# A change to a kernel

A Trainium2 kernel in Tile for eight cores. Each change is traced through the code before it is run; then its result is given, and at the end why.

## The inputs

From the reference program:

~~~python
D_MODEL = 1024
BATCH = 1
SEQ = 1024
DEPTH = 2
CHUNK = 64
HEAD_DIM = 64
A_Q_HEADS = 8
A_KV_HEADS = 2
A_WINDOW = 128
A_WINDOW_CHUNKS = A_WINDOW // CHUNK
B_HEADS = 8
SB_BLOCK = 128
C_HEADS = 16
C_LEFT_CHUNKS = 8
C_REL_CLIP = 256
C_REL_SIZE = (CHUNK - 1) + C_REL_CLIP + 1
T5_BUCKETS = 32
T5_MAX_DIST = 128
N_GROUPS = 4
EXPERTS_PER_GROUP = 8
N_EXPERTS = N_GROUPS * EXPERTS_PER_GROUP
D_EXPERT = 512
MOE_TOP_K = 2
MOE_BLOCK = 128
DEEPNORM_ALPHA = (2 * DEPTH) ** 0.25
DEEPNORM_BETA = (8 * DEPTH) ** -0.25
LN_EPS = 1e-5
NEG_INF = -1e30
N_EVEN = (DEPTH + 1) // 2
N_ODD = DEPTH // 2
A_Q_W = A_Q_HEADS * HEAD_DIM
A_KV_W = A_KV_HEADS * HEAD_DIM
B_W = B_HEADS * HEAD_DIM
AB_SPLIT_SIZES = (A_Q_W, A_KV_W, A_KV_W, B_W, B_W, B_W)
AB_IN = sum(AB_SPLIT_SIZES)
AB_OUT = A_Q_W + B_W
C_W = C_HEADS * HEAD_DIM
kernel_name = "hybrid_swa_stickbreak_chunkattn_hmoe"
_drawn_inputs = setup_float32
def setup_float32(seed: int = 0) -> dict:
    key = jax.random.key(0)
    ks = jax.random.split(key, 18)
    f32 = jnp.float32
    nrm = lambda k, shape, sc: jax.random.normal(k, shape, f32) * sc
    return {
        "x": nrm(ks[0], (BATCH, SEQ, D_MODEL), 1.0),
        "ab_w_in": nrm(ks[1], (N_EVEN, D_MODEL, AB_IN), D_MODEL ** -0.5),
        "ab_w_out": nrm(ks[2], (N_EVEN, AB_OUT, D_MODEL), AB_OUT ** -0.5 * DEEPNORM_BETA),
        "ab_sinks": nrm(ks[3], (N_EVEN, A_Q_HEADS), 0.5),
        "t5_bias": nrm(ks[4], (T5_BUCKETS, A_Q_HEADS), 0.5),
        "c_w_in": nrm(ks[5], (N_ODD, D_MODEL, 3 * C_W), D_MODEL ** -0.5),
        "c_w_out": nrm(ks[6], (N_ODD, C_W, D_MODEL), C_W ** -0.5 * DEEPNORM_BETA),
        "c_rel_bias": nrm(ks[7], (N_ODD, C_HEADS, C_REL_SIZE), 0.5),
        "ln_gain": 1.0 + nrm(ks[8], (DEPTH, 2, D_MODEL), 0.02),
        "ln_bias": nrm(ks[9], (DEPTH, 2, D_MODEL), 0.02),
        "moe_w_group": nrm(ks[10], (DEPTH, D_MODEL, N_GROUPS), D_MODEL ** -0.5),
        "moe_b_group": nrm(ks[11], (DEPTH, N_GROUPS), 0.01),
        "moe_w_router": nrm(ks[12], (DEPTH, N_GROUPS, D_MODEL, EXPERTS_PER_GROUP), D_MODEL ** -0.5),
        "moe_b_router": nrm(ks[13], (DEPTH, N_GROUPS, EXPERTS_PER_GROUP), 0.01),
        "moe_w_gate": nrm(ks[14], (DEPTH, N_EXPERTS, D_MODEL, D_EXPERT), D_MODEL ** -0.5),
        "moe_w_up": nrm(ks[15], (DEPTH, N_EXPERTS, D_MODEL, D_EXPERT), D_MODEL ** -0.5),
        "moe_w_down": nrm(ks[16], (DEPTH, N_EXPERTS, D_EXPERT, D_MODEL), D_EXPERT ** -0.5 * DEEPNORM_BETA),
    }
def setup_float32(seed=0):
    import zlib
    import numpy as np
    out = dict(_drawn_inputs(seed))
    spreads = {}
    factors = {'ab_sinks': 25.416,
     'c_rel_bias': 2.957,
     'moe_b_group': 17.033,
     'moe_b_router': 7.258,
     't5_bias': 2.956}
    for name, (base, spread) in spreads.items():
        noise = np.random.default_rng([zlib.crc32(name.encode()), seed]).standard_normal(out[name].shape)
        drawn = base * np.exp(spread * noise) if base else spread * noise
        out[name] = jnp.asarray(drawn.astype(out[name].dtype))
    for name, factor in factors.items():
        out[name] = (out[name] * factor).astype(out[name].dtype)
    return out
def setup_inputs():
    return {k: jnp.asarray(v).astype(jnp.bfloat16) for k, v in setup_float32(0).items()}
~~~

## The kernel

This version passes the check below. Parts that the changes do not touch are left out, as marked.

~~~python
import numpy as np
import ml_dtypes
import concourse.bass as bass
import concourse.tile as tile
from concourse import mybir
from concourse.libnrt import (
    TRN2_NUM_CORES_PER_NODE as NODE,
    PhysicalAddress,
    get_dma_mask_from_physical,
    logical_to_physical_core_id,
)
from concourse.kernels.custom_comms.mesh import (
    tile_mesh_alltoall_device,
    tile_mesh_einops_device,
)
ACT = mybir.ActivationFunctionType
ALU = mybir.AluOpType
AX = mybir.AxisListType
BF = mybir.dt.bfloat16
F32 = mybir.dt.float32
F16 = mybir.dt.float16
U32 = mybir.dt.uint32
RG = [list(range(8))]
NEG = -1e30
ALPHA = float((2 * 2) ** 0.25)
EPS = 1e-5
IA = 1.0 / ALPHA
C = 24
NE = 4
M = NE * C
def input_shard_spec():
    return {}
def _t5_bucket(rel):
    nb, max_exact = 16, 8
    ret = np.where(rel > 0, nb, 0)
    n = np.abs(rel)
    nf = np.maximum(n, 1).astype(np.float32)
    large = max_exact + (
        np.log(nf / np.float32(max_exact)) / np.float32(np.log(128 / max_exact)) * np.float32(nb - max_exact)
    ).astype(np.int32)
    large = np.minimum(large, nb - 1)
    return ret + np.where(n < max_exact, n, large)
def _constants():
    p = np.arange(128)
    ident = np.eye(128)
    tri = -(p[:, None] >= p[None, :]).astype(np.float32)
    nones = -np.ones((128, 128))
    upper = (p[:, None] < p[None, :]).astype(np.float32)
    anti = (p[:, None] + p[None, :] == 127).astype(np.float32)
    onehot = np.zeros((128, 384))
    r = np.arange(383)
    onehot[_t5_bucket(r - 255), r] = 1.0
    return np.concatenate([ident, tri, nones, upper, anti, onehot], axis=1).astype(ml_dtypes.bfloat16)
def kernel(tc, ins, outs):
    nc = tc.nc
# ... lines 56 to 58 left out
    def enter(guard):
        obj = guard.__enter__()
        ctx.append(guard)
        return obj
    const = enter(tc.sbuf_pool(name="const", bufs=1))
    wpool = enter(tc.sbuf_pool(name="wpool", bufs=2))
    pools = [wpool, wpool]
    keep = enter(tc.sbuf_pool(name="keep", bufs=1))
    psum1 = enter(tc.psum_pool(name="psum1", bufs=2))
    wide = [None]
    def open_wide(name):
        wide[0] = tc.psum_pool(name=name, bufs=1)
        return wide[0].__enter__()
    def close_wide():
        wide[0].__exit__(None, None, None)
    psum = [open_wide("wide0")]
    def pbank(shape, dtype=F32, name="pbank"):
        return psum1.tile(shape, dtype, name=name, tag="b1", bufs=2)
    def pbig(shape, dtype=F32, name="pbig"):
        return psum[0].tile(shape, dtype, name=name, tag="big", bufs=3)
    def after(inst, *others):
        for o in others:
            tc.add_manual_dep(
                inst.ins,
                o.ins.name,
                mybir.DependencyInfo(mybir.DependencyClass.Sync, mybir.DependencyReason.DATA),
                reason="bulk loads behind the small ones",
            )
    def act_set(name, pin=True):
        ins_ = nc.scalar.preload_act_table_set(name)
        if pin:
            tc.keep_in_program_order(ins_)
        return ins_
    def warm(n, scratch=None):
        if scratch is None:
            scratch = pbank([128, 512], name="warm")[:]
        for _ in range(n):
            nc.tensor.matmul(scratch, lhsT=zero[:, 0:128], rhs=zero[:], start=True, stop=True, skip_group_check=True)
    zero = const.tile([128, 512], BF, name="zero")
# ... lines 98 to 100 left out
    fence = []
    def evac(dst, src, scale=None):
        flip[0] ^= 1
        if flip[0]:
            if scale is None:
                nc.vector.tensor_copy(dst, src)
            else:
                nc.vector.tensor_scalar_mul(dst, src, scale)
        elif scale is None:
            nc.scalar.copy(dst, src)
        else:
            nc.scalar.mul(dst, src, scale)
    cst = const.tile([128, 1024], BF, name="cst")
    table = nc.inline_tensor(_constants(), name="cst_table")
    def load_constants(lo, hi):
        nc.sync.dma_start(out=cst[:, lo:hi], in_=table[:, lo:hi])
    load_constants(0, 128)
    ident, tri, nones, upper, anti = (cst[:, i * 128 : (i + 1) * 128] for i in range(5))
    oh5 = cst[0:32, 640 : 640 + 383]
    dram = enter(tc.tile_pool(name="dram", bufs=1, space=bass.MemoryType.DRAM))
    ph0 = tc.sbuf_pool(name="ph0", bufs=1)
    p0 = ph0.__enter__()
    wo = p0.tile([128, 8, 1024], BF, name="wo")
    qkA = p0.tile([64, 8, 2, 128], BF, name="qkA")
    qkB = p0.tile([128, 8, 2, 128], BF, name="qkB")
    v = p0.tile([128, 8, 128], BF, name="v")
    yT = p0.tile([128, 1024], BF, name="yT")
    outer0 = p0
    ph0a = tc.sbuf_pool(name="ph0a", bufs=1)
    p0 = ph0a.__enter__()
    xT = p0.tile([128, 8, 128], BF, name="xT")
    sendA = p0.tile([64, 8, 2, 128], BF, name="sendA")
    sendB = p0.tile([128, 8, 2, 128], BF, name="sendB")
    sendV = p0.tile([128, 8, 128], BF, name="sendV")
    w_ab = ins["ab_w_in"][0].rearrange("(t p) n -> p t n", p=128)
    t5c = const.tile([32, 1], BF, name="t5c")
    nc.scalar.dma_start(out=t5c[:], in_=ins["t5_bias"][:, bass.ds(pid, 1)])
    sink = const.tile([128, 1], BF, name="sink")
    nc.scalar.dma_start(out=sink[:], in_=ins["ab_sinks"][0:1, bass.ds(pid, 1)].partition_broadcast(128))
    xown = const.tile([128, 1024], BF, name="xown")
    nc.sync.dma_start(out=xown[:], in_=x_in[0, bass.ds(pid * 128, 128), :])
    def load_wab(name, lo, n):
        t = p0.tile([128, 8, n], BF, name=name)
        nc.sync.dma_start(out=t[:], in_=w_ab[:, :, lo : lo + n])
        return t
# ... lines 146 to 150 left out
    w_qa = p0.tile([128, 8, 512], BF, name="w_qa")
    rel = const.tile([128, 2, 3], BF, name="rel")
    nc.vector.memset(rel[64:128, :, 2], 0.0)
    for h in range(2):
        for kt in range(3):
            n = 128 if kt < 2 else 64
            nc.gpsimd.dma_start(
                out=rel[0:n, h, kt : kt + 1],
                in_=ins["c_rel_bias"][0, bass.ds(pid * 2 + h, 1), kt * 128 : kt * 128 + n].rearrange("o n -> n o"),
            )
    def before(block):
        nc.gpsimd.affine_select(
            out=block, in_=block, pattern=[[1, 128]], compare_op=ALU.is_gt, fill=0.0, base=0, channel_multiplier=-1
        )
    t5b = const.tile([32, 128], BF, name="t5b")
    nc.gpsimd.tensor_copy(t5b[:], t5c[:].to_broadcast([32, 128]))
    sinkf = const.tile([128, 1], F32, name="sinkf")
    nc.gpsimd.tensor_copy(sinkf[:], sink[:])
    wr = const.tile([128, 2, 8, 40], BF, name="wr")
    rb = const.tile([1, 2, 40], BF, name="rb")
    ones1 = const.tile([1, 128], BF, name="ones1")
# ... lines 172 to 190 left out
    nhalf = const.tile([128, 1], F32, name="nhalf")
    nc.vector.memset(nhalf[:], -0.5)
    iota = const.tile([128, 8 * M], F16, name="iota")
# ... lines 194 to 196 left out
    def load_ln(l, *behind, names=("ln_gain", "ln_bias")):
        for nm in names:
            lnt[nm] = keep.tile([128, 2, 1024], BF, name=nm)
            dma = nc.sync.dma_start(
                out=lnt[nm][:].rearrange("p k n -> p (k n)"),
                in_=ins[nm][l : l + 1].rearrange("o k n -> o (k n)").partition_broadcast(128),
            )
            after(dma, *behind)
    last_load = []
    def expert_weights(nm, l, e):
        return ins[nm][l, bass.ds(e, 1)].rearrange("o (t p) f -> p (o t) f", p=128)
    def load_weights(l, experts, *behind, parts=3):
        tiles = []
        last_load.clear()
        for e in experts:
            g = pools[e // 2].tile([128, 8, 512], BF, name="wg", tag="wg")
            u = pools[e // 2].tile([128, 8, 512], BF, name="wu", tag="wu")
            d = pools[e // 2].tile([128, 4, 1024], BF, name="wd", tag="wd")
            tiles.append((g, u, d))
            load_parts(l, e, tiles[-1], (0, 1, 2)[:parts], *behind)
        return tiles
    def load_parts(l, e, tiles, which, *behind):
        for k in which:
            nm = ("moe_w_gate", "moe_w_up", "moe_w_down")[k]
            dma = nc.sync.dma_start(out=tiles[k][:], in_=expert_weights(nm, l, e * 8 + pid))
            after(dma, *behind)
            last_load.append(dma)
    def load_wc(j, *behind):
        tag = ("wg", "wu", "wd")[j % 3]
        t = wpool.tile([128, 4, 1024] if tag == "wd" else [128, 8, 512], BF, name=tag, tag=tag)
        view = t[:].rearrange("p a b -> p (a b)").rearrange("p (t n) -> p t n", n=512)
        col = (1024, 1536, 0, 512, 2048, 2560)[j]
        dma = nc.sync.dma_start(out=view, in_=w_c[:, :, col : col + 512])
        after(dma, *behind)
        last_load.append(dma)
        wc1.append(view)
    def toeplitz(name, vec, width, n):
        buf = dram.tile([128, width], BF, name=name + "_d")
        nc.sync.dma_start(out=buf[:], in_=vec)
        res = const.tile([128, n], BF, name=name)
        b = buf[:]
        src = bass.AP(b.tensor, b.offset + 127, [[width - 1, 128], [1, n]])
        fence.append(nc.sync.dma_start(out=res[:], in_=src))
        return res
    qdone = [None]
    def transposed_heads(w, cols, dst, which, scale=None, ps=None):
        if ps is None:
            ps = pbank([128, 4, 128], name="heads")
        for j in range(cols // 128):
            for d in range(8):
                nc.tensor.matmul(
                    ps[:, j, :], lhsT=w[:, d, j * 128 : (j + 1) * 128], rhs=xT[:, d, :], start=d == 0, stop=d == 7
                )
        out_ = dst.rearrange("p (j o) k t -> p o j k t", o=2)
        done = []
        for o in range(2):
            a, b = out_[:, o, :, which], ps[64 * o : 64 * o + 64]
            if o == 0:
                if scale is None:
                    done.append(nc.scalar.copy(a, b))
                else:
                    done.append(nc.scalar.mul(a, b, scale))
            elif scale is None:
                done.append(nc.vector.tensor_copy(a, b))
            else:
                done.append(nc.vector.tensor_scalar_mul(a, b, scale))
        return done
    def project_kva():
        psk, psv = (pbig([128, 1024], name=n)[:, 0:128] for n in ("ka", "va"))
        for d in range(8):
            nc.tensor.matmul(psk, lhsT=w_kva[:, d, 0:128], rhs=xT[:, d, :], start=d == 0, stop=d == 7)
        for d in range(8):
            nc.tensor.matmul(psv, lhsT=xT[:, d, :], rhs=w_kva[:, d, 128:256], start=d == 0, stop=d == 7)
        for h in range(2):
# ... lines 271 to 273 left out
            )
            nc.scalar.copy(
                sendV[:, four, 0:64], psv[:, 64 * h : 64 * h + 64].unsqueeze(1).to_broadcast([128, 4, 64])
            )
    def project_vb():
        ps = pbank([128, 8, 64], name="vb")
        for d in range(8):
            nc.tensor.matmul(
                ps[:].rearrange("p s n -> p (s n)"), lhsT=xT[:, d, :], rhs=w_vb[:, d, :], start=d == 0, stop=d == 7
            )
        nc.vector.tensor_copy(sendV[:, :, 64:128], ps[:])
    def bias_a():
        pv = pbig([128, 1024], name="pv")[:, 0:383]
        nc.tensor.matmul(pv, lhsT=t5b[:], rhs=oh5, start=True, stop=True)
        vec5 = p0.tile([128, 383], BF, name="vec5")
        nc.vector.tensor_copy(vec5[:], pv)
        biasA = toeplitz("biasA", vec5[:], 383, 256)
        return biasA
# ... lines 292 to 295 left out
    relb = keep.tile([128, 2, 3, 128], BF, name="relb")
    def bias_vectors():
        after(nc.gpsimd.tensor_copy(relb[:], rel[:].unsqueeze(3).to_broadcast([128, 2, 3, 128])), weighed[0])
    def bias_c():
        for h in range(2):
            vecc = keep.tile([128, 767], BF, name=f"vecc{h}")
            pv2 = pbank([128, 320])
            for kt in range(3):
                n = 128 if kt < 2 else 64
                r0 = 702 - 128 * kt - (n - 1) - 383
                nc.tensor.matmul(
# ... lines 307 to 312 left out
    with tc.manual_schedule(engines={mybir.EngineType.PE, mybir.EngineType.DVE, mybir.EngineType.Activation}):
        warm(7)
        pt = pbank([128, 8, 128], BF, name="pt")
        for d in range(8):
            nc.tensor.transpose(pt[:, d, :], xown[:, d * 128 : (d + 1) * 128], ident)
        nc.vector.tensor_copy(xT[:], pt[:])
        warm(8, pbig([128, 1024], name="warm")[:, 0:512])
        transposed_heads(w_kb, 512, sendB[64:128], 1)
        warm(6, pbig([128, 1024], name="warm")[:, 0:512])
        sent = transposed_heads(w_qb, 512, sendB[64:128], 0, 0.125)
        tile_mesh_alltoall_device(
# ... lines 324 to 329 left out
        after(nc.sync.dma_start(out=w_qa[:], in_=w_ab[:, :, 0:512]), *sent)
        project_kva()
        act_set("softplus", False)
        biasA = bias_a()
        warm(5, pbig([128, 1024], name="warm")[:, 0:512])
        project_vb()
        tile_mesh_alltoall_device(tc, v[:], sendV[:], replica_groups=RG, stream="v")
    weights = []
    def load_wo(k, *behind):
        dma = nc.sync.dma_start(
            out=wo[64 * k : 64 * k + 64, :, :],
            in_=ins["ab_w_out"][0, 512 * k : 512 * k + 512, :].rearrange("(r p) n -> p r n", p=64),
        )
        after(dma, *behind)
    def load_rest(*behind):
        load_wo(1, *behind)
        load_router(0, *behind)
        weights.extend(load_weights(0, (0,), *behind, parts=2))
    ph0b = tc.sbuf_pool(name="ph0b", bufs=1)
    p0 = ph0b.__enter__()
    zs = []
    def slot_of(kb):
        return 1 + (kb + 1) % 2 if weighing and kb > 2 else kb % 3
    weighing = []
    def scores_b(kb, between=()):
        W = 1024 - 128 * kb
        while len(zs) < 3:
            zs.append(pbig([128, 1024], name=f"z{len(zs)}"))
        z = zs[slot_of(kb)]
        pieces = [(a, min(512, W - a)) for a in range(0, W, 512)]
# ... lines 360 to 376 left out
    def b_softplus(kb, between=()):
        W = 1024 - 128 * kb
        scores_b(kb, between)
        z = zs[slot_of(kb)]
        s = p0.tile([128, W], BF, name=f"sp{kb}")
# ... lines 382 to 384 left out
        if kb < 7:
            tail = p0.tile([128, W - 128], BF, name=f"tail{kb}")
# ... lines 387 to 390 left out
    def b_weights(kb):
        W = 1024 - 128 * kb
# ... lines 393 to 411 left out
        w = p0.tile([128, W], BF, name=f"wB{kb}")
# ... lines 413 to 429 left out
    mx = p0.tile([128, 8], F32, name="mx")
    nmx = p0.tile([128, 8], F32, name="nmx")
    sums = p0.tile([128, 8], F32, name="sums")
    esk = p0.tile([128, 8], F32, name="esk")
    pA = p0.tile([128, 8, 256], BF, name="pA")
    def a_scores(ps, i, j):
        lo = 0 if i else 128
        nc.tensor.matmul(
            ps[:, j, lo:256],
            lhsT=qkA[:, i, 0, :],
            rhs=qkA[:, i - 1 + lo // 128 : i + 1, 1, :],
            start=j == 0,
            stop=j == 1,
            skip_group_check=True,
        )
    def a_bias(ps, i2):
        sA = p0.tile([128, 2, 256], F32, name="sA", tag="sA", bufs=3)
        s2 = slice(2 * i2, 2 * i2 + 2)
        for j in range(2):
            i = 2 * i2 + j
            lo = 0 if i else 128
            if i == 0:
                nc.gpsimd.memset(sA[:, 0, 0:128], NEG)
# ... lines 453 to 458 left out
    def a_exp(ps, i2):
# ... lines 460 to 466 left out
        nc.vector.tensor_add(sums[:, s2], sums[:, s2], esk[:, s2])
        nc.vector.reciprocal(sums[:, s2], sums[:, s2])
        for j in range(2):
            i = 2 * i2 + j
            nc.vector.tensor_scalar_mul(pA[:, i, :], pA[:, i, :], sums[:, i : i + 1])
    def a_transpose(i4):
        pt = pbank([128, 4, 2, 128], BF, name="ptA")
        for j in range(4):
            i = 4 * i4 + j
            for k in range(2):
                nc.tensor.transpose(pt[:, j, k, :], pA[:, i, k * 128 : (k + 1) * 128], ident)
        ptS = p0.tile([128, 4, 2, 128], BF, name="ptS", tag="ptS", bufs=2)
        nc.vector.tensor_copy(ptS[:], pt[:])
        return ptS
    def a_values(i4, ptS):
        po = pbank([128, 512], name="poA")
        for j in range(4):
            i = 4 * i4 + j
            dst = po[0:64, j * 128 : (j + 1) * 128]
            if i > 0:
                nc.tensor.matmul(dst, lhsT=v[:, i - 1, 0:64], rhs=ptS[:, j, 0, :], start=True, stop=False)
            nc.tensor.matmul(dst, lhsT=v[:, i, 0:64], rhs=ptS[:, j, 1, :], start=i == 0, stop=True)
        nc.vector.tensor_scalar_mul(yT[0:64, i4 * 512 : (i4 + 1) * 512], po[0:64, :], IA)
    def a_pair(i2):
        ps = pbank([128, 2, 256], name="psA")
        return ps, [lambda z, j=j: a_scores(ps, 2 * i2 + j, j) for j in range(2)]
    with tc.manual_schedule(engines={mybir.EngineType.PE, mybir.EngineType.Activation}):
        ps = pbank([128, 4, 128], name="heads")
        for kb in range(7, -1, -1):
            b_softplus(kb)
            if 2 <= kb <= 4:
                warm(1, ps[:].rearrange("p j t -> p (j t)"))
            if kb == 4:
                load_wo(0, *softplus0)
# ... lines 501 to 515 left out
        def a_begin(i2):
            ps, parts = a_pair(i2)
            for f in parts:
                f(None)
            if i2 == 0:
                for rows, cols in ((slice(0, 64), slice(0, 64)), (slice(0, 64), slice(192, 256)), (slice(64, 128), slice(0, 128))):
                    after(nc.vector.memset(biasA[rows, cols], NEG), *softplus0)
            sA.append(a_bias(ps, i2))
# ... lines 524 to 558 left out
    def a2a_and_project(y, wo_tile, resid):
        yR = keep.tile([128, 8, 128], BF, name="yR")
        tile_mesh_alltoall_device(
            tc, yR[:], y[:].rearrange("p (s f) -> p s f", s=8), replica_groups=RG
        )
        mix = []
        with tc.manual_schedule(engines={mybir.EngineType.PE}):
            scratch = pbig([128, 1024], name="warm")[:, 0:512]
            for _ in range(6):
                sending[0] = nc.tensor.matmul(
                    scratch, lhsT=zero[:, 0:128], rhs=y[:, 512:1024], start=True, stop=True, skip_group_check=True
                )
            if not biasC:
                bias_c()
            for h in range(2):
                m = pbank([128, 512], name="mix")
                cols = slice(h * 512, (h + 1) * 512)
                nc.tensor.matmul(m[:], lhsT=ident, rhs=resid[:, cols], start=True, stop=False)
                for r in range(8):
                    mm = nc.tensor.matmul(m[:], lhsT=yR[:, r, :], rhs=wo_tile[:, r, cols], start=False, stop=r == 7)
                    projected[0] = mm
                mix.append(m)
            warm(8, pbig([128, 1024], name="warm")[:, 0:512])
        return mix
    def layer_norm(mix, li):
        gain, shift = lnt["ln_gain"][:, li % 2, :], lnt["ln_bias"][:, li % 2, :]
        stats = keep.tile([128, 2, 6], F32, name="ln_st")
        for h in range(2):
            nc.vector.bn_stats(stats[:, h, :], mix[h][:])
        mv = keep.tile([128, 2], F32, name="ln_mv")
        nc.vector.bn_aggr(mv[:], stats[:])
        rstd = keep.tile([128, 1], F32, name="ln_rs")
        nc.vector.tensor_scalar_add(rstd[:], mv[:, 1:2], EPS / (ALPHA * ALPHA))
        nc.gpsimd.tensor_tensor(rstd[:], rstd[:], nhalf[:], op=ALU.pow)
        tmp = keep.tile([128, 1024], F32, name="ln_t")
        yb = keep.tile([128, 1024], BF, name="ln_b", bufs=2)
# ... lines 595 to 600 left out
    def transpose_tokens(pool, yb, name):
        yt = pool.tile([128, 8, 128], BF, name=name)
        for h in range(2):
            pt = pbank([128, 4, 128], BF, name="ptT")
            for d in range(4):
                o = (4 * h + d) * 128
                nc.tensor.transpose(pt[:, d, :], yb[:, o : o + 128], ident)
            if h == 0:
                nc.scalar.copy(yt[:, 0:4, :], pt[:])
            else:
                nc.vector.tensor_copy(yt[:, 4:8, :], pt[:])
        return yt
    slot0 = const.tile([128, 32], F32, name="slot0")
# ... lines 614 to 617 left out
    def overflow(pool, l, xb, xt, wt, idx, wts2, V2, cnt):
        I32 = mybir.dt.int32
        g, u, dn = wt
        cmax = pool.tile([1, 1], F32, name="cmax")
        nc.vector.reduce_max(out=cmax[:], in_=cnt[0:1].rearrange("p s e -> p (s e)"), axis=AX.X)
        cmi = pool.tile([1, 1], I32, name="cmi")
        nc.vector.tensor_copy(cmi[:], cmax[:])
        top = nc.values_load(cmi[0:1, 0:1], min_val=0, max_val=128, skip_runtime_bounds_check_because="a count of 128 tokens")
        with tc.If(top > C, preferred_fallthrough_block=False):
            over = pool.tile([128, 32], F32, name="over")
            nc.vector.tensor_sub(over[:], V2[:], slot0[:])
            nc.vector.tensor_scalar(over[:], over[:], float(C), None, op0=ALU.is_ge)
            wov = pool.tile([128, 34], F32, name="wov")
            junk2 = pool.tile([128, 32], F32, name="junk2")
# ... lines 632 to 640 left out
            extra = pool.tile([128, 1024], F32, name="extra")
            nc.vector.tensor_copy(extra[:], xb[:])
            hO = pool.tile([128, 4, 128], BF, name="hO")
            sgO = pool.tile([128, 128], BF, name="sgO")
            left = pool.tile([1, 34], I32, name="left")
            nc.vector.memset(left[:], 0)
            nc.vector.tensor_copy(left[0:1, 0:32].rearrange("p (e s) -> p s e", e=NE), cnt[0:1])
            with tc.For_i(0, 32, 1) as ex:
# ... lines 649 to 651 left out
                with tc.If(held > C, preferred_fallthrough_block=False):
                    for dst, nm in ((g, "moe_w_gate"), (u, "moe_w_up"), (dn, "moe_w_down")):
                        nc.sync.dma_start(out=dst[:], in_=expert_weights(nm, l, ex))
                    for m in range(4):
                        pgo = pbank([128, 2, 128], name="pgo")
                        for k, wk in enumerate((g, u)):
                            for d in range(8):
# ... lines 659 to 667 left out
                    for h in range(2):
                        c = slice(h * 512, (h + 1) * 512)
                        poo = pbank([128, 512], name="poo")
                        for m in range(4):
                            nc.tensor.matmul(poo[:], lhsT=hO[:, m, :], rhs=dn[:, m, c], start=m == 0, stop=m == 3)
# ... lines 673 to 675 left out
                wsh = pool.tile([128, 33], F32, name="wsh")
                nc.vector.tensor_copy(wsh[:], wov[:, 1:34])
                nc.vector.tensor_copy(wov[:, 0:33], wsh[:])
                lsh = pool.tile([1, 33], I32, name="lsh")
# ... lines 680 to 682 left out
    def moe(pool, l, xb, wts):
        half = 4 * M
        xs = [pool.tile([128, 8, half], BF, name=f"xs{k}") for k in range(2)]
        xr = [pool.tile([128, 8, half], BF, name=f"xr{k}") for k in range(2)]
        cnt = pool.tile([16, 8, NE], BF, name="cnt")
        cnr = pool.tile([16, 8, NE], BF, name="cnr")
        P = pool.tile([128, 8 * M], BF, name="P")
        P2 = pool.tile([128, 8 * M], BF, name="P2")
        Ps = pool.tile([128, 8 * M], BF, name="Ps")
        g8 = pool.tile([128, 8], F32, name="g8")
        pen = pool.tile([128, 4], F32, name="pen")
        em = pool.tile([128, 4, 8], F32, name="em")
        t8 = pool.tile([128, 8], F32, name="t8")
        ti = pool.tile([128, 8], U32, name="ti")
        E = pool.tile([128, 32], BF, name="E")
        idx = pool.tile([128, 2], F32, name="idx")
        V = pool.tile([128, 32], F32, name="V")
        V2 = pool.tile([128, 32], F32, name="V2")
        slot = pool.tile([128, 2], F32, name="slot")
        junk = pool.tile([128, 2, 32], F32, name="junk")
        ngm = pool.tile([128, 2], F32, name="ngm")
        gs = pool.tile([128, 1], F32, name="gs")
        ge = pool.tile([128, 4], F32, name="ge")
        e1 = pool.tile([128, 1], F32, name="e1")
        wts2 = pool.tile([128, 2], F32, name="wts2")
        den = pool.tile([128, 1], F32, name="den")
        V_ = nc.vector
        with tc.manual_schedule(
            engines={mybir.EngineType.PE, mybir.EngineType.DVE, mybir.EngineType.Activation}
        ):
            xt = transpose_tokens(pool, xb, "x1T")
            pl = pbank([128, 40])
            nc.tensor.matmul(pl[:], lhsT=ones1[:], rhs=rb[:, l, :], start=True, stop=False)
            for d in range(8):
                nc.tensor.matmul(pl[:], lhsT=xt[:, d, :], rhs=wr[:, l, d, :], start=False, stop=d == 7)
            scratch = pbig([128, 1024], name="warm")[:, 0:512]
            warm(3, scratch)
            V_.max(g8[:], pl[:, 0:8])
            V_.tensor_scalar(pen[:], pl[:, 0:4], g8[:, 0:1], NEG, op0=ALU.is_lt, op1=ALU.mult)
# ... lines 722 to 726 left out
            V_.tensor_scalar(E[:], emf, t8[:, 1:2], None, op0=ALU.is_ge)
            pp = pbank([128, 64])
            nc.tensor.matmul(pp[:, 0:32], lhsT=upper, rhs=E[:], start=True, stop=True, skip_group_check=True)
            nc.tensor.matmul(pp[:, 32:64], lhsT=nones, rhs=E[:], start=True, stop=True, skip_group_check=True)
            warm(8, scratch)
            V_.max_index(ti[:], t8[:], emf)
            V_.tensor_copy(idx[:], ti[:, 0:2])
# ... lines 734 to 751 left out
            for d in range(8):
                pg = pbig([128, 1024], name="pg")
                for a, n in ((0, 512), (512, 8 * M - 512)):
                    hot = (P, P2) if d == 0 else (Ps,)
                    for one in hot:
                        nc.tensor.matmul(
# ... lines 758 to 762 left out
                        )
                dst = xs[d // 4][:, :, d % 4 * M : (d % 4 + 1) * M]
                src = pg[:, 0 : 8 * M].rearrange("p (s m) -> p s m", s=8)
                if d == 7:
                    packed = nc.scalar.copy(dst[:, 0:5], src[:, 0:5])
                    V_.tensor_copy(dst[:, 5:8], src[:, 5:8])
                elif d % 2 == 0:
                    nc.scalar.copy(dst, src)
                else:
                    V_.tensor_copy(dst, src)
                if d % 4 == 3:
                    tile_mesh_alltoall_device(
# ... lines 775 to 783 left out
            V_.tensor_scalar(den[:], e1[:], 1.0, gs[:], op0=ALU.add, op1=ALU.mult)
            V_.reciprocal(den[:], den[:])
            V_.tensor_scalar_mul(wts2[:, 0:1], den[:], IA)
            V_.tensor_mul(wts2[:, 1:2], wts2[:, 0:1], e1[:])
# ... lines 788 to 790 left out
            Po = pool.tile([128, 8 * M], BF, name="Po")
# ... lines 792 to 797 left out
            most = pool.tile([1, NE], F32, name="most")
            nc.vector.reduce_max(out=most[:], in_=cnr[0:1].rearrange("p s e -> p e s"), axis=AX.X)
            rows_i = pool.tile([1, NE], mybir.dt.int32, name="rows_i")
            nc.vector.tensor_scalar(rows_i[:], most[:], float(C), 1.0, op0=ALU.min, op1=ALU.max)
            PT = pool.tile([128, 2, NE, 128], BF, name="PT")
            pt = pbank([128, 2, NE, 128], BF, name="ptP")
            for k, rows in ((0, 128), (1, 64)):
                for e in range(NE):
                    nc.tensor.transpose(pt[0:rows, k, e, :], parts[k][:, e * rows : (e + 1) * rows], ident)
            nc.scalar.copy(PT[:, 0], pt[:, 0])
            nc.scalar.copy(PT[0:64, 1], pt[0:64, 1])
        rec = [pool.tile([128, NE, 1024], BF, name="rec0"), pool.tile([64, NE, 1024], BF, name="rec1")]
        hTs = {}
        acc3 = []
        def gate_up(e, m2):
            g, u, dn = wts[e]
            if m2 == 0:
                hTs[e] = pool.tile([128, 4, 8 * C], BF, name="hT", tag="hT", bufs=2)
# ... lines 816 to 834 left out
            sg = pool.tile([128, 2, 8, C], BF, name="sg", tag="sg", bufs=2)
            nc.scalar.activation(sg[:], pgt, ACT.Silu)
            for lo, n in ((0, 16), (16, 8)):
                for mm in range(2):
                    nc.vector.tensor_mul(
                        hT[:, 2 * m2 + mm, 8 * lo : 8 * (lo + n)].rearrange("p (s k) -> p s k", s=8),
                        sg[:, mm, :, lo : lo + n],
                        put[:, mm, :, lo : lo + n],
                    )
        def send(e, k, ob):
            tile_mesh_einops_device(
                tc,
                rec[k][:, e, :],
                ob[:],
                rearrange="R (S k) d -> S (R k) d",
                sizes={"S": 8},
                replica_groups=RG,
                stream=f"back{e % 2}{k}",
            )
        def down(e):
            dn, hT = wts[e][2], hTs[e]
            po = acc3[2]
            for h in range(2):
                for m in range(4):
                    nc.tensor.matmul(
                        po[:, h * 512 : (h + 1) * 512],
                        lhsT=hT[:, m, 0:128],
                        rhs=dn[:, m, h * 512 : (h + 1) * 512],
                        start=m == 0,
                        stop=m == 3,
                    )
            ob = pool.tile([128, 1024], BF, name="ob", tag="ob", bufs=2)
            nc.vector.tensor_copy(ob[:, 0:512], po[:, 0:512])
            nc.scalar.copy(ob[:, 512:1024], po[:, 512:1024])
            send(e, 0, ob)
            po2 = pbank([128, 512], name="po2")
            for m in range(4):
                for h in range(2):
                    nc.tensor.matmul(
                        po2[64 * h : 64 * h + 64, :],
                        lhsT=hT[:, m, 128:192],
                        rhs=dn[:, m, h * 512 : (h + 1) * 512],
                        start=m == 0,
                        stop=m == 3,
                        skip_group_check=True,
                    )
            ob2 = pool.tile([64, 1024], BF, name="ob2", tag="ob2", bufs=2)
            nc.vector.tensor_copy(ob2[:, 0:512], po2[0:64, :])
            nc.scalar.copy(ob2[:, 512:1024], po2[64:128, :])
            send(e, 1, ob2)
        n_e = []
        for e in range(NE):
            n_e.append(
                nc.values_load(
                    rows_i[0:1, e : e + 1], engines=[mybir.EngineType.PE], min_val=1, max_val=C,
                    skip_runtime_bounds_check_because="clamped to 1..C just above",
                )
            )
        with tc.manual_schedule(engines={mybir.EngineType.PE}):
            for k in range(3):
                acc3.append(pbig([128, 1024], name=f"acc{k}"))
                for h in range(2):
                    nc.tensor.matmul(acc3[k][:, 512 * h : 512 * h + 512], lhsT=zero[:, 0:128], rhs=zero[:], start=True, stop=True)
            warm(5, acc3[2][:, 0:512])
            for e in range(NE):
                nc.tensor.move_shape(
                    [nc.tensor.shape_register(2 * e), nc.tensor.shape_register(2 * e + 1)],
                    [[(1, n_e[e]), (C, 8)], [(1, n_e[e]), (half, 8)]],
                )
            for e in range(NE):
                gate_up(e, 0)
                if e:
                    down(e - 1)
                gate_up(e, 1)
            mix = [acc3[0][:, 0:512], acc3[0][:, 512:1024]]
            halves = [slice(0, 512), slice(512, 1024)]
            def combine(e, h):
                for k, rows in ((0, 128), (1, 64)):
                    last = nc.tensor.matmul(
                        mix[h],
                        lhsT=PT[0:rows, k, e, :],
                        rhs=rec[k][:, e, halves[h]],
                        start=e == 0 and k == 0,
                        stop=False,
                        skip_group_check=True,
                    )
                return last
            for e in range(2):
                for h in range(2):
                    combine(e, h)
            down(NE - 1)
            for h in range(2):
                combined[0] = combine(2, h)
            warm(8, acc3[1][:, 0:512])
        overflow(pool, l, xb, xt, wts[3], idx, wts2, V2, cnt)
        with tc.manual_schedule(engines={mybir.EngineType.PE}):
            for h in range(2):
                nc.tensor.matmul(
                    mix[h], lhsT=ident, rhs=xb[:, halves[h]], start=False, stop=False, skip_group_check=True
                )
            for h in range(2):
                combine(3, h)
        return mix
    acc = a2a_and_project(yT, wo, xown)
    ph0b.__exit__(None, None, None)
    ph0a.__exit__(None, None, None)
    ph0.__exit__(None, None, None)
    pools[1] = enter(tc.sbuf_pool(name="wpool2", bufs=2))
    load_parts(0, 0, weights[0], (2,), sending[0])
    weights.extend(load_weights(0, (1,), sending[0]))
    weights.extend(load_weights(0, (2,), projected[0], parts=1))
    weights.extend(load_weights(0, (3,), parts=0))
    x1b = layer_norm(acc, 0)
    with tc.sbuf_pool(name="moe0", bufs=1) as mp:
        acc = moe(mp, 0, x1b, weights)
        pools[:] = [pools[1], wpool]
        for j in (4, 5):
            load_wc(j, combined[0])
    x2b = layer_norm(acc, 1)
    with tc.sbuf_pool(name="ph1", bufs=1) as p1:
        x2T = transpose_tokens(p1, x2b, "x2T")
        sends = [p1.tile([128, 8, 128], BF, name=n) for n in ("k_send", "q_send", "v_send")]
        tiles1 = [p1.tile([128, 8, 128], BF, name=n) for n in ("kT1", "qT1", "v1")]
        with tc.manual_schedule(
            engines={mybir.EngineType.PE, mybir.EngineType.DVE, mybir.EngineType.Activation}
        ):
            for i in range(3):
                for h in range(2):
                    if h == 0:
                        ps = pbig([128, 1024], name="qkv0")[:, 0:512].rearrange("p (s n) -> p s n", s=4)
                    else:
                        ps = pbank([128, 4, 128], name="qkv1")[:]
                    if i < 2:
                        for s in range(4):
                            for d in range(8):
                                nc.tensor.matmul(
                                    ps[:, s, :],
                                    lhsT=wc1[2 * i + h][:, d, s * 128 : (s + 1) * 128],
                                    rhs=x2T[:, d, :],
                                    start=d == 0,
                                    stop=d == 7,
                                )
                    else:
                        for d in range(8):
                            nc.tensor.matmul(
                                ps.rearrange("p s n -> p (s n)"),
                                lhsT=x2T[:, d, :],
                                rhs=wc1[4 + h][:, d, :],
                                start=d == 0,
                                stop=d == 7,
                            )
                    dst, src = sends[i][:, 4 * h : 4 * h + 4, :], ps
                    if i == 1:
                        qdone[0] = nc.scalar.mul(dst, src, 0.125)
                    elif h == 0:
                        nc.scalar.copy(dst, src)
                    else:
                        qdone[0] = nc.vector.tensor_copy(dst, src)
                tile_mesh_alltoall_device(tc, tiles1[i][:], sends[i][:], replica_groups=RG, stream=f"qkv{i}")
        kT, qT = (t[:].rearrange("p r n -> p (r n)") for t in tiles1[:2])
        v = tiles1[2]
        wo1 = p1.tile([128, 8, 1024], BF, name="wo1")
        dma = nc.sync.dma_start(out=wo1[:], in_=ins["c_w_out"][0].rearrange("(r p) n -> p r n", p=128))
        after(dma, qdone[0])
        load_ln(1, qdone[0])
        load_router(1, qdone[0])
        weights = load_weights(1, (0,), qdone[0]) + load_weights(1, (1,), qdone[0], parts=1)
        yT1 = p1.tile([128, 1024], BF, name="yT1")
        ytok = p1.tile([128, 8, 128], BF, name="ytok")
        scores, probs, sums1, banks = {}, {}, {}, {}
        def blocks_of(i):
            return min(i, 4) + 1
        def c_scores(i):
            nk = blocks_of(i)
            W, t0 = 128 * nk, i - nk + 1
            for h in range(2):
                scores[i, h] = pbig([128, 1024], name="psC")
            sums1[i] = p1.tile([128, 2], F32, name="sm", tag="sm", bufs=4)
            for a in range(0, W, 512):
                b = min(W, a + 512)
                for h in range(2):
                    hs = slice(64 * h, 64 * h + 64)
                    nc.tensor.matmul(
                        scores[i, h][:, a:b],
                        lhsT=qT[hs, i * 128 : (i + 1) * 128],
                        rhs=kT[hs, t0 * 128 + a : t0 * 128 + b],
                        start=True,
                        stop=True,
                        skip_group_check=True,
                    )
        def c_softmax(i, h):
            W = 128 * blocks_of(i)
            neg = p1.tile([128, 640], F32, name="neg", tag="neg", bufs=3)
            nm = p1.tile([128, 1], F32, name="nm", tag="nm", bufs=4)
            nc.vector.tensor_tensor_reduce(
                out=neg[:, 0:W], in0=scores[i, h][:, 0:W], in1=biasC[h][:, 640 - W : 640], scale=-1.0, scalar=-NEG,
                op0=ALU.add, op1=ALU.min, accum_out=nm[:],
            )
            pb = p1.tile([128, 640], BF, name="pb", tag="pb", bufs=6)
            nc.scalar.activation(
                pb[:, 0:W], neg[:, 0:W], ACT.Exp, bias=nm[:], scale=-1.0, accum_out=sums1[i][:, h : h + 1]
            )
            probs[i, h] = pb
        def c_transpose(i, h):
            nk = blocks_of(i)
            bank = pbank([128, 512], name="ptC")
            pt = bank[:, 0:320].bitcast(BF).rearrange("p (k q) -> p k q", k=5)
            for k in range(nk):
                nc.tensor.transpose(pt[:, k, :], probs[i, h][:, k * 128 : (k + 1) * 128], ident)
            pts = p1.tile([128, 5, 128], BF, name="pts", tag="pts", bufs=4)
            banks[i, h] = (bank, pts)
            return pts[:, 0:nk, :], pt[:, 0:nk, :]
        def c_values(i, h):
            nk = blocks_of(i)
            hs = slice(64 * h, 64 * h + 64)
            bank, pts = banks[i, h]
            po = bank[:, 320:384]
            for k in range(nk):
                nc.tensor.matmul(
                    po, lhsT=pts[:, k, :], rhs=v[:, i - nk + 1 + k, hs], start=k == 0, stop=k == nk - 1
                )
            nc.vector.tensor_scalar(ytok[:, i, hs], po, sums1[i][:, h : h + 1], IA, op0=ALU.mult, op1=ALU.mult)
        with tc.manual_schedule(
            engines={mybir.EngineType.PE, mybir.EngineType.DVE, mybir.EngineType.Activation}
        ):
            after(act_set("exp_and_others", False), qdone[0])
            warm(6, pbig([128, 1024], name="warm")[:, 0:512])
            for i in range(2):
                c_scores(i)
                for h in range(2):
                    c_softmax(i, h)
            for i in range(8):
                if i < 3:
                    warm(3, pbig([128, 1024], name="warm")[:, 0:512])
                dst0, src0 = c_transpose(i, 0)
                dst1, src1 = c_transpose(i, 1)
                nc.scalar.copy(dst1, src1)
                nc.vector.tensor_copy(dst0, src0)
                nc.vector.reciprocal(sums1[i][:], sums1[i][:])
                if i + 2 < 8:
                    c_scores(i + 2)
                    c_softmax(i + 2, 0)
                c_values(i, 0)
                if i + 2 < 8:
                    c_softmax(i + 2, 1)
                c_values(i, 1)
                if i % 4 == 3:
                    pt = pbank([128, 4, 128], BF, name="ptY")
                    for j in range(4):
                        nc.tensor.transpose(pt[:, j, :], ytok[:, i - 3 + j, :], ident)
                    dst, src = yT1[:, (i - 3) * 128 : (i + 1) * 128], pt[:].rearrange("p j t -> p (j t)")
                    if i == 3:
                        nc.vector.tensor_copy(dst, src)
                    else:
                        nc.scalar.copy(dst, src)
        acc = a2a_and_project(yT1, wo1, x2b)
        load_parts(1, 1, weights[1], (1, 2), sending[0])
        weights.extend(load_weights(1, (2,), sending[0], parts=2))
        weights.extend(load_weights(1, (3,), parts=0))
    x3b = layer_norm(acc, 2)
    with tc.sbuf_pool(name="moe1", bufs=1) as mp:
        acc = moe(mp, 1, x3b, weights)
    x4b = layer_norm(acc, 3)
    with tc.sbuf_pool(name="fin", bufs=1) as fp:
        fin = fp.tile([128, 8, 1024], BF, name="fin")
        rows = out[0].rearrange("(r p) n -> p r n", p=128)
        with tc.collective(replica_groups=RG, shared_outs=[fin[:]], sems=1) as cc:
            (recv,) = cc.sems
            for arm in tc.SwitchCoreId([mybir.EngineType.Pool], n=4 * NODE):
                rank = arm.logical % 8
                if rank:
                    first = logical_to_physical_core_id(arm.logical - rank, arm.node_id_4 & 1, trn_type="TRN2")
                    mask = get_dma_mask_from_physical(arm.pa.phys, first)
                    pa = PhysicalAddress.from_phys(first)
                    cc.remote_dma(
                        fin[:, rank, :], x4b[:], remote_sem=recv, pid=pa.pnc, routing_id=pa.rid, dma_engine_mask=mask
                    )
                else:
                    arrivals = sum(
                        get_dma_mask_from_physical(
                            logical_to_physical_core_id(arm.logical + r, arm.node_id_4 & 1, trn_type="TRN2"), arm.pa.phys
                        ).bit_count()
                        for r in range(1, 8)
                    )
                    cc.wait_entry_barrier(synchronizes=[fin[:]])
                    cc.wait_inc(recv, arrivals, acquire=[fin[:]])
        with tc.If(pid == 0):
            nc.sync.dma_start(out=rows[:, 0, :], in_=x4b[:])
            nc.sync.dma_start(out=rows[:, 1:8, :], in_=fin[:, 1:8, :])
    close_wide()
    for guard in reversed(ctx):
        guard.__exit__(None, None, None)
~~~

## The check

Each version is built for the chip and then run in the instruction-level simulator with its race detector on. The run must end, and the outputs must be finite and agree with the reference within bounds. A version can fail by a data race, a semaphore race, a deadlock, NaN or inf, wrong values, a read of memory that it has not written, or a refusal by the build. The simulator fills memory that was never written with NaN and refuses most reads of bytes that still belong to an earlier tile. Tile gives a tile its slot at its first write; tiles of one tag take their slots in the order in which the code first writes them, while other ready work may be reordered; a deadlock over slots is found when the kernel is built.

## Change 1, to the kernel above

~~~diff
--- before.py
+++ after.py
@@ -1002,13 +1002,15 @@
         yT1 = p1.tile([128, 1024], BF, name="yT1")
         ytok = p1.tile([128, 8, 128], BF, name="ytok")
         scores, probs, sums1, banks = {}, {}, {}, {}
+        close_wide()
+        psum[0] = open_wide("wide1")
         def blocks_of(i):
             return min(i, 4) + 1
         def c_scores(i):
             nk = blocks_of(i)
             W, t0 = 128 * nk, i - nk + 1
             for h in range(2):
-                scores[i, h] = pbig([128, 1024], name="psC")
+                scores[i, h] = psum[0].tile([128, 1024], F32, name="psC", tag="s", bufs=2)
             sums1[i] = p1.tile([128, 2], F32, name="sm", tag="sm", bufs=4)
             for a in range(0, W, 512):
                 b = min(W, a + 512)
@@ -1037,7 +1039,10 @@
             probs[i, h] = pb
         def c_transpose(i, h):
             nk = blocks_of(i)
-            bank = pbank([128, 512], name="ptC")
+            if i % 2:
+                bank = psum[0].tile([128, 512], F32, name="ptC", tag="t", bufs=2)
+            else:
+                bank = pbank([128, 512], name="ptC")
             pt = bank[:, 0:320].bitcast(BF).rearrange("p (k q) -> p k q", k=5)
             for k in range(nk):
                 nc.tensor.transpose(pt[:, k, :], probs[i, h][:, k * 128 : (k + 1) * 128], ident)
@@ -1058,35 +1063,36 @@
             engines={mybir.EngineType.PE, mybir.EngineType.DVE, mybir.EngineType.Activation}
         ):
             after(act_set("exp_and_others", False), qdone[0])
-            warm(6, pbig([128, 1024], name="warm")[:, 0:512])
             for i in range(2):
                 c_scores(i)
                 for h in range(2):
                     c_softmax(i, h)
-            for i in range(8):
+            for i in range(9):
                 if i < 3:
-                    warm(3, pbig([128, 1024], name="warm")[:, 0:512])
-                dst0, src0 = c_transpose(i, 0)
-                dst1, src1 = c_transpose(i, 1)
-                nc.scalar.copy(dst1, src1)
-                nc.vector.tensor_copy(dst0, src0)
-                nc.vector.reciprocal(sums1[i][:], sums1[i][:])
+                    warm(3)
+                if i < 8:
+                    moves = [c_transpose(i, h) for h in range(2)]
+                    nc.scalar.copy(*moves[1])
+                    nc.vector.tensor_copy(*moves[0])
+                    nc.vector.reciprocal(sums1[i][:], sums1[i][:])
                 if i + 2 < 8:
                     c_scores(i + 2)
-                    c_softmax(i + 2, 0)
-                c_values(i, 0)
-                if i + 2 < 8:
-                    c_softmax(i + 2, 1)
-                c_values(i, 1)
-                if i % 4 == 3:
+                for h in range(2):
+                    if i + 2 < 8:
+                        c_softmax(i + 2, h)
+                    if i:
+                        c_values(i - 1, h)
+                if i in (4, 8):
                     pt = pbank([128, 4, 128], BF, name="ptY")
                     for j in range(4):
-                        nc.tensor.transpose(pt[:, j, :], ytok[:, i - 3 + j, :], ident)
-                    dst, src = yT1[:, (i - 3) * 128 : (i + 1) * 128], pt[:].rearrange("p j t -> p (j t)")
-                    if i == 3:
+                        nc.tensor.transpose(pt[:, j, :], ytok[:, i - 4 + j, :], ident)
+                    dst, src = yT1[:, (i - 4) * 128 : i * 128], pt[:].rearrange("p j t -> p (j t)")
+                    if i == 4:
                         nc.vector.tensor_copy(dst, src)
                     else:
                         nc.scalar.copy(dst, src)
+        close_wide()
+        psum[0] = open_wide("wide2")
         acc = a2a_and_project(yT1, wo1, x2b)
         load_parts(1, 1, weights[1], (1, 2), sending[0])
         weights.extend(load_weights(1, (2,), sending[0], parts=2))
~~~

### Trace

1. The hunks in diff order.
   - Before `blocks_of`: `close_wide()` and `open_wide("wide1")` replace the PSUM pool that holds tag `big`.
   - `c_scores`: score tiles move to tag `s`, bufs=2, [128,1024] F32, two banks each.
   - `c_transpose`: odd `i` takes tag `t`, bufs=2, one bank each; even `i` stays in `b1`.
   - Loop: the `warm(6, pbig...)` goes; `warm(3)` now has no scratch, so it takes a `pbank`. The loop runs 9 trips, `c_values` runs one trip late, and `ptY` moves to i = 4 and 8.
   - After the loop: `close_wide()` and `open_wide("wide2")`.

2. PSUM space. Before: `big` 3 × 2 banks plus `b1` 2 × 1 bank, 8 in all. In `wide1`: `s` 2 × 2 + `t` 2 × 1 = 6, plus `b1` 2, again 8. The Trainium skill's PSUM page gives 8 banks of 2 KiB per partition, so the sum fits exactly.

3. Is any `big` tile still in use when `wide0` closes? The `qkv0` tiles are read by the copies into `sends`, all traced earlier. The `acc` of `moe` was read by `layer_norm(acc, 1)`, whose body is partly left out, but `x2b` is consumed before this point. No later printed line names an old `big` tile: `mix` in `a2a_and_project` is `pbank`, and its `warm` scratch is a fresh `pbig` after `wide2` opens. `pbig` itself is not called between the two switches, since both `warm` calls with `pbig` were removed from this section. Closed.

4. Tag `s` with two slots. Prologue: `c_scores(0)` takes both slots; `c_softmax(0, h)` reads them on VectorE; `c_scores(1)` reuses them after those reads, which come earlier in the code. At i=0 `c_scores(2)` needs (1,0) and (1,1), read by the prologue's `c_softmax(1, h)`, also earlier. At i=5 `c_scores(7)` needs the tiles of 6, read at i=4. Each release precedes its reuse in program order, so this tag makes no cycle.

5. SBUF tags with the later `c_values`. `sm`, bufs=4: at trip i the tiles i-1, i, i+1 and i+2 are live, four. `pts`, bufs=4: (i-1, 0), (i-1, 1), (i, 0), (i, 1), four. `pb`, bufs=6: the two tiles of i are read by the transposes at the head of trip i, those of i+1 are pending, and two of i+2 are written: six at most. All three fit.

6. Indices. At i=1 `c_values(0, h)` reads `banks[0, h]`, set at i=0. At i=8 `c_values(7, h)` reads `banks[7, h]`, set at i=7; `if i < 8` skips transposes there. `ptY` at i=4 covers `ytok` 0..3 and `yT1` columns 0..512; at i=8 it covers 4..7 and 512..1024. Every block is written once, after its `c_values`.

7. PE data in a `ptC` bank: transposes fill columns 0:320, the copies read them into `pts`, and `c_values` then writes `bank[:, 320:384]` with `start=k == 0`. The copies of the same bank come before the matmuls by their dependence on `pts`. Clearing the written bits of the bank leaves the data alone. The values come out as intended if the section runs.

8. Tag `b1`, two slots, by hand, starting with both free once earlier users finish.
   - i=0: `warm(3)` makes tile W0, slot 0. `c_transpose(0, 0)` takes slot 1. `c_transpose(0, 1)` takes slot 0 after W0's matmuls.
   - Still at i=0: `if i: c_values(i - 1, h)` is skipped. Both banks of 0 stay live, since `po = bank[:, 320:384]` is written and read only by `c_values(0, h)`.
   - i=1: `if i < 3: warm(3)` reaches `scratch = pbank([128, 512], name="warm")[:]`, so W1 is the next `b1` tile.

9. Which slot can W1 get? Slot 1 belongs to bank (0,0), slot 0 to bank (0,1). A tile is released after all its accessors; for (0,0) the last is `nc.vector.tensor_scalar(ytok[:, i, hs], po, ...)` of `c_values(0, 0)`, fed by TensorE matmuls. In the code those matmuls come later in trip i=1, after W1, after `c_transpose(1, h)` and after `c_scores(3)`.

10. Could the scheduler move W1 behind them? The section stands in `with tc.manual_schedule(engines={PE, DVE, Activation})`, which as its name and use say fixes these engines' order to that of the code; W1 is a TensorE matmul and so are the `c_values` matmuls. So W1's first write waits for a release that needs a TensorE instruction queued behind W1. TensorE cannot pass over it: MATMULs start and complete in program order, as the Trainium skill's TensorE page states. The cycle is W1 → release of (0,0) → `c_values(0, 0)` → W1. Bank (0,1) offers no way out, as its `c_values` is later still.

11. Did the version before have that cycle? There `warm` used `pbig`, and `c_values(i, 0)` and `c_values(i, 1)` ended both banks within trip i, before any further `pbank`. The delayed `c_values` together with `warm(3)` in `b1` creates it.

12. A second instance at i=4. `c_transpose(4, h)` is even, so both `b1` slots hold (4,0) and (4,1), live until `c_values(4, h)` at i=5. Then `if i in (4, 8)` asks for `pt = pbank(..., name="ptY")` at i=4: its TensorE transposes wait for banks whose `c_values` follow on the same queue. So even without `warm(3)` the section would stick. At i=8 the banks of 6 were finished at i=7 and 7 lives in tag `t`, so that `ptY` gets a slot.

13. Tag `t`: banks of 1 are used at i=1 and finished at i=2; those of 3 are first written at i=3. No conflict there. For `b1` without the warm and `ptY` tiles, the banks of 0 end at i=1 and those of 2 begin at i=2; alternating tags alone would have worked.

14. Weighing: space, indices, values and the SBUF tags close. The `b1` wait at trip i=1 is certain on the fixed TensorE order, with a second at i=4. The expected result is a deadlock over slots, found when the kernel is built, before any race or value can be met.

Verdict before the run: it deadlocks (chance of passing: 4 in 100).

### Result

The version deadlocked.

~~~text
concourse.bass_interp.DeadlockException: Deadlock detected!
Tile warm_1951 (needed by I-1952, InstMatmult from kernel.py::96) is waiting for a slot of tag 'b1' of pool 'psum1' (bufs=2); all of that tag's slots are held by ptC_1927, ptC_1930.
If the tiles on a line above must be live at the same time, raise bufs= for their tag or give some of them another tag.
Core 0, ins I-1953, InstMatmult from kernel.py::96 deadlocked waiting for instruction I-1952, InstMatmult from kernel.py::96 to start in instruction I-1953
Core 0, ins I-1954, InstMatmult from kernel.py::96 deadlocked waiting for instruction I-1953, InstMatmult from kernel.py::96 to start in instruction I-1954
Core 0, ins I-1956, InstMatmult from kernel.py::1048 deadlocked waiting for instruction I-1954, InstMatmult from kernel.py::96 to start in instruction I-1956
Core 0, ins I-1957, InstMatmult from kernel.py::1048 deadlocked waiting for instruction I-1956, InstMatmult from kernel.py::1048 to start in instruction I-1957
Core 0, ins I-1960, InstMatmult from kernel.py::1048 deadlocked waiting for instruction I-1957, InstMatmult from kernel.py::1048 to start in instruction I-1960
Core 0, ins I-1963, InstTensorCopy from kernel.py::1075 deadlocked waiting for instruction I-1961, InstMatmult from kernel.py::1048 to complete in instruction I-1963
Core 0, ins I-1963, InstTensorCopy from kernel.py::1075 deadlocked waiting for instruction I-1960, InstMatmult fro
~~~

## Trying a fix

Steps 8 to 11 found it: warm_1951 (I-1952) is W1, and ptC_1927 and ptC_1930 are the two banks of i=0. Step 12 found the hidden `ptY` case. Each needs a slot of the opposite parity, which tag `t` supplies.

~~~diff
--- before.py
+++ after.py
@@ -1069,5 +1069,7 @@
                     c_softmax(i, h)
             for i in range(9):
-                if i < 3:
+                if i == 1:
+                    warm(3, psum[0].tile([128, 512], F32, name="warm", tag="t", bufs=2)[:])
+                elif i < 3:
                     warm(3)
                 if i < 8:
@@ -1084,5 +1086,5 @@
                         c_values(i - 1, h)
                 if i in (4, 8):
-                    pt = pbank([128, 4, 128], BF, name="ptY")
+                    pt = psum[0].tile([128, 4, 128], BF, name="ptY", tag="t", bufs=2)
                     for j in range(4):
                         nc.tensor.transpose(pt[:, j, :], ytok[:, i - 4 + j, :], ident)
~~~

At i=1 tag `t` is empty, and W1 ends before (1,1) needs its slot. At i=2 the banks of 0 are done. At i=4 and i=8 the banks of 3 and 7 have ended before `ptY`, whose copy frees its slot for later tiles. The total stays at eight banks. The remaining risk is a race or pool-switch fault that the deadlock hid; the traced orders make that unlikely. Chance of passing: 88 in 100.

The patched version passed the check.

The patched version passed the check, so the `warm` tile of i=1 and both `ptY` tiles get slots in tag `t`, and the check met no other fault behind the deadlock; it was not run on a chip. The patch cures the fault for the check and keeps the delayed `c_values`, the parity of the `ptC` banks and every warm-up matmul. The `ptY` tiles and the `warm` tile of i=1 now share tag `t`'s two slots with the odd banks; the `warm` tiles of i=0 and i=2 stay in `b1`. Neither hunk was tested alone.

## Why change 1 failed

The rule that decides the case is in the message and in the check's text: a tile waits for its first write while all slots of its tag are held, and a slot is freed only after the last use of its holder. On an engine kept in code order, that last use must not be queued behind the write that waits. Before the change `warm` drew from `pbig`, and both `c_values` of trip i ended its banks before the next `pbank`.

On a chip. The build stops while the instructions are being ordered, so no program exists and nothing reaches a chip.

The trace in hindsight. The verdict was right, and by the real cause; steps 8 to 10 decided it. The counts hold on a second reading: 8 PSUM banks, four `sm`, four `pts`, six `pb`, and `b1` full at i=0 and i=4. Step 12's second cycle was not run by itself, and the patched version avoids it, since `ptY` there uses tag `t`. Step 10 took the meaning of `manual_schedule` from its name; the chain of matmuls in the message, each waiting for the one before to start, supports it. Step 3 rested partly on left-out lines of `layer_norm`; the pass of the patched version, which keeps the same two pool switches, supports its reading.

To carry over. When a consumer is moved one loop trip later under a fixed engine order, list every tile that stays live across the trip boundary and check each later request for the same tag, scratch and warm-up tiles included, against its bufs.
